# A change to a kernel

A Trainium2 kernel in raw Bass. Each change is traced through the code before it is run; then its result is given, and at the end why.

## The inputs

From the reference program:

~~~python
D_MODEL = 1024
BATCH = 1
SEQ = 1024
DEPTH = 1
CHUNK = 64
D_MIX = D_MODEL
SWA_HEADS = 8
SWA_KV_HEADS = 2
SWA_HEAD_DIM = 64
SWA_GROUP = SWA_HEADS // SWA_KV_HEADS
SWA_WIDTH = SWA_HEADS * SWA_HEAD_DIM
SWA_KV_WIDTH = SWA_KV_HEADS * SWA_HEAD_DIM
WINDOW = 128
WINDOW_CHUNKS = WINDOW // CHUNK
GLA_HEADS = 4
GLA_KEY_DIM = 64
GLA_VAL_DIM = 128
GLA_K_WIDTH = GLA_HEADS * GLA_KEY_DIM
GLA_V_WIDTH = GLA_HEADS * GLA_VAL_DIM
GLA_GATE_RANK = 16
GLA_TAU = 16.0
N_EXPERTS = 32
TOP_K = 4
D_FF_EXPERT = D_MODEL
SWIGLU_LIMIT = 7.0
SWIGLU_ALPHA = 1.702
EXPERT_BLOCK = 128
EPS = 1e-6
IN_SPLITS = (SWA_WIDTH, SWA_KV_WIDTH, SWA_KV_WIDTH, GLA_K_WIDTH, GLA_K_WIDTH, GLA_V_WIDTH, GLA_GATE_RANK, GLA_V_WIDTH)
D_IN_PROJ = sum(IN_SPLITS)
kernel_name = "hymba_gla_swa_sink_moe_adaln_block"
_drawn_inputs = setup_inputs
def setup_inputs(seed: int = 0) -> dict:
    key = jax.random.key(seed)
    ks = jax.random.split(key, 24)
    L, D, E, F = DEPTH, D_MODEL, N_EXPERTS, D_FF_EXPERT
    def nrm(k, shape, scale):
        return jax.random.normal(k, shape, jnp.float32) * scale
    return {
        "x": nrm(ks[0], (BATCH, SEQ, D), 1.0),
        "c": nrm(ks[1], (BATCH, D), 1.0),
        "norm1_g": 1.0 + nrm(ks[2], (L, D), 0.05),
        "w_ada": nrm(ks[3], (L, D, 6 * D), 0.5 * D ** -0.5),
        "b_ada": nrm(ks[4], (L, 6 * D), 0.02),
        "w_in": nrm(ks[5], (L, D, D_IN_PROJ), D ** -0.5),
        "q_norm_g": 1.0 + nrm(ks[6], (L, SWA_HEAD_DIM), 0.05),
        "k_norm_g": 1.0 + nrm(ks[7], (L, SWA_HEAD_DIM), 0.05),
        "sinks": nrm(ks[8], (L, SWA_HEADS), 0.5),
        "w_gla_gate2": nrm(ks[9], (L, GLA_GATE_RANK, GLA_K_WIDTH), GLA_GATE_RANK ** -0.5),
        "b_gla_gate": nrm(ks[10], (L, GLA_K_WIDTH), 0.1),
        "gla_norm_g": 1.0 + nrm(ks[11], (L, GLA_VAL_DIM), 0.05),
        "w_out": nrm(ks[12], (L, D_MIX, D), D_MIX ** -0.5),
        "norm2_g": 1.0 + nrm(ks[13], (L, D), 0.05),
        "w_router": nrm(ks[14], (L, D, E), D ** -0.5),
        "b_router": nrm(ks[15], (L, E), 0.01),
        "w_gate": nrm(ks[16], (L, E, D, F), D ** -0.5),
        "b_gate": nrm(ks[17], (L, E, F), 0.02),
        "w_up": nrm(ks[18], (L, E, D, F), D ** -0.5),
        "b_up": nrm(ks[19], (L, E, F), 0.02),
        "w_down": nrm(ks[20], (L, E, F, D), F ** -0.5),
        "b_down": nrm(ks[21], (L, E, D), 0.02),
    }
def setup_inputs(seed=0):
    import zlib
    import numpy as np
    out = dict(_drawn_inputs(seed))
    spreads = {}
    factors = {'norm1_g': 2.822,
     'q_norm_g': 7.469,
     'k_norm_g': 8.0,
     'sinks': 8.0,
     'b_gla_gate': 4.481,
     'gla_norm_g': 3.776,
     'b_router': 24.985,
     'b_gate': 34.066,
     'b_up': 47.561,
     'b_down': 34.093,
     'norm2_g': 3.872}
    for name, (base, spread) in spreads.items():
        noise = np.random.default_rng([zlib.crc32(name.encode()), seed]).standard_normal(out[name].shape)
        drawn = base * np.exp(spread * noise) if base else spread * noise
        out[name] = __import__('jax').numpy.asarray(drawn.astype(out[name].dtype))
    for name, factor in factors.items():
        out[name] = (out[name] * factor).astype(out[name].dtype)
    return out
~~~

## The kernel

This version passes the check below. Parts that the changes do not touch are left out, as marked.

~~~python
import math
from contextlib import ExitStack
import numpy as np
import concourse.bass as bass
from concourse import mybir
F32 = mybir.dt.float32
F32R = mybir.dt.float32r
I32 = mybir.dt.int32
U32 = mybir.dt.uint32
ALU = mybir.AluOpType
ACT = mybir.ActivationFunctionType
AX_X = mybir.AxisListType.X
P = 128
D = 1024
T = 1024
KT = D // P
NT = T // P
CH = 64
QH, KVH, HD = 8, 2, 64
GH, GK, GV = 4, 64, 128
RANK = 16
QW, KW, VW = QH * HD, KVH * HD, KVH * HD
GKW, GVW = GH * GK, GH * GV
# ... lines 24 to 27 left out
C_LR = C_GV + GVW
C_OG = C_LR + RANK
W_IN = C_OG + GVW
# ... lines 31 to 54 left out
def constants():
# ... lines 56 to 73 left out
    parts = {
        "ident": np.eye(P, dtype=np.float32),
# ... lines 76 to 94 left out
def wait(eng, sem, value):
    if isinstance(value, int) and value <= 0:
        return
    eng.wait_ge(sem, value)
# ... lines 99 to 108 left out
def build(nc, a, out):
    ctx = ExitStack()
    with ctx:
# ... lines 112 to 120 left out
        tr0, tr1, pj0, pj1, pj2, sa, s_b, gb = [
            ctx.enter_context(nc.psum_tensor(n, [P, 512], F32))
            for n in ("tr0", "tr1", "pj0", "pj1", "pj2", "sa", "s_b", "gb")]
# ... lines 124 to 139 left out
        ident = cst("ident")
# ... lines 141 to 176 left out
        yT = sb(early, "yT", [P, KT, P])
# ... lines 178 to 185 left out
        gv = sb(early, "gv", [P, GVW])
        gate = sb(early, "gate", [P, GVW])
        ge = sb(early, "ge", [P, GVW])
        y = sb(early, "y", [P, GVW])
        osq = sb(early, "osq", [P, GVW])
# ... lines 191 to 267 left out
        v_steps, v_ready = sem("v_steps"), sem("v_ready")
# ... lines 269 to 273 left out
        gqk_filled, gqk_ready, gv_filled, gv_ready = sem("gqk_filled"), sem("gqk_ready"), sem("gv_filled"), sem("gv_ready")
        og_filled, ge_ready, gate_steps, gate_ready = sem("og_filled"), sem("ge_ready"), sem("gate_steps"), sem("gate_ready")
# ... lines 276 to 278 left out
        kg_filled, kg_ready = sem("kg_filled"), sem("kg_ready")
# ... lines 280 to 283 left out
        yt_filled, yT_ready, y_stored = sem("yt_filled"), sem("yT_ready"), sem("y_stored")
# ... lines 285 to 316 left out
        def _(sp):
            sp.dma_start(c_col[:], a["c"].rearrange("b (k p) -> p (b k)", p=P),
                         allow_slow_non_contiguous=True).then_inc(c_loaded, 16)
            sp.dma_start(const[:], a["const"]).then_inc(const_loaded, 16)
            w_ada = a["w_ada"][0].rearrange("(k p) n -> p k n", p=P)
            for i in range(12):
                s = i % 3
                if i >= 3:
                    sp.wait_ge(mod_filled, i - 2)
                sp.dma_start(ada[s][:], w_ada[:, :, i * 512:(i + 1) * 512]).then_inc(ada_loaded[s], 16)
                sp.dma_start(b_row[s][:], a["b_ada"][:, i * 512:(i + 1) * 512]).then_inc(ada_loaded[s], 16)
                if i == 1:
                    sp.dma_start(n_wide[:, 0, :], a["norm1_g"].broadcast_to([P, D])).then_inc(norms_loaded, 16)
                    sp.dma_start(n_wide[:, 1, :], a["norm2_g"].broadcast_to([P, D])).then_inc(norms_loaded, 16)
            sp.dma_start(w_in[:], a["w_in"][0].rearrange("(k p) n -> p k n", p=P)).then_inc(w_in_loaded, 16)
            for s in range(3):
                sp.wait_ge(mod_taken[s], 4)
            sp.dma_start(x_in[:], a["x"][0, 0:P, :]).then_inc(x_loaded, 16)
            sp.dma_start(w_g2[:], a["w_gla_gate2"][0]).then_inc(small_loaded, 16)
            sp.dma_start(bg_wide[:], a["b_gla_gate"].broadcast_to([P, GKW])).then_inc(small_loaded, 16)
            sp.dma_start(gn_wide[:], a["gla_norm_g"].broadcast_to([P, GV])).then_inc(small_loaded, 16)
            for half in range(2):
                lo, hi = half * HD, half * HD + HD
                sp.dma_start(qk_g[lo:hi, 0:1], a["q_norm_g"].rearrange("a d -> d a"),
                             allow_slow_non_contiguous=True).then_inc(small_loaded, 16)
                sp.dma_start(qk_g[lo:hi, 1:2], a["k_norm_g"].rearrange("a d -> d a"),
                             allow_slow_non_contiguous=True).then_inc(small_loaded, 16)
                for chunk in range(2):
                    sp.dma_start(sink[lo:hi, 4 * chunk:4 * chunk + 4],
                                 a["sinks"].rearrange("a (j two) -> a two j", two=2)[:, half, :].broadcast_to([CH, 4]),
                                 allow_slow_non_contiguous=True).then_inc(small_loaded, 16)
            def load_x(n):
                sp.wait_ge(h_steps, n * 6 - 2)
                sp.dma_start(x_in[:], a["x"][0, bass.ds(n * P, P), :]).then_inc(x_loaded, 16)
            def store_y(m):
                sp.wait_ge(pv_a, m + 1)
                sp.wait_ge(pv_b, m + 1)
                sp.wait_ge(yT_ready, m + 1)
# ... lines 355 to 363 stand in the diff
            sp.dma_start(w_o[:], a["w_out"][0].rearrange("(k p) n -> p k n", p=P)).then_inc(rt_loaded, 16)
            sp.dma_start(w_r[:], a["w_router"][0].rearrange("(k p) e -> p k e", p=P)).then_inc(rt_loaded, 16)
            sp.dma_start(br_wide[:], a["b_router"].broadcast_to([P, NE])).then_inc(rt_loaded, 16)
            def load_c(t, s):
                sp.dma_start(y_in[s][:].rearrange("p k t -> p (k t)"),
                             y_dram[bass.ds(t, 1)].rearrange("a p n -> (a p) n")).then_inc(yx_loaded[s], 16)
                sp.dma_start(x_res[s][:], a["x"][0, bass.ds(t * P, P), :]).then_inc(yx_loaded[s], 16)
            sp.wait_ge(y_stored, 16 * (NT - 1))
            load_c(0, 0)
            load_c(1, 1)
            store_y(NT - 1)
            w_of = [a["w_gate"][0], a["w_up"][0], a["w_down"][0]]
            last_b = [(la_ready, NT), (y_ready, NT), (s0_ready, NT)]
            def load_w(e, b, ci):
                which, c = chunk_of(ci)
                s = ci % NRAW
                g = b * NCH + ci - NRAW + 1
                if not (isinstance(g, int) and g <= 0):
                    wait_split(sp, b, ci - NRAW, g)
                src = w_of[which]
                src = src[bass.ds(e, 1)].rearrange("a (k p) n -> p (a k) n", p=P)
                sp.dma_start(raw[s][:], src[:, :, c * WCOLS:(c + 1) * WCOLS]).then_inc(raw_loaded[s], 16)
            def wait_split(eng, b, ci, g):
                eng.wait_ge(hi_ready, g)
                apart(eng)
                bb, cc = (b, ci) if ci >= 0 else (b - 1, ci + NCH)
                on_pool = sum(1 for x in range(cc + 1) if x in POOL_CHUNKS)
                pool_count = bb * len(POOL_CHUNKS) + on_pool
                dve_count = bb * (NCH - len(POOL_CHUNKS)) + (cc + 1 - on_pool)
                if cc in POOL_CHUNKS:
                    eng.wait_ge(lo_pool, pool_count)
                else:
                    eng.wait_ge(lo_dve, dve_count)
            for sm, v in last_b:
                sp.wait_ge(sm, v)
            sp.wait_ge(y_stored, 16 * NT)
# ... lines 400 to 406 left out
            with sp.Fori(0, NT // 2 - 1) as i:
# ... lines 408 to 420 left out
            with sp.Fori(1, NE) as b:
# ... lines 422 to 425 left out
            with sp.If(further > 0):
                total = sp.value_load(blocks[0:1, 0:1], min_val=NE + 1, max_val=NE + MAXOV)
                with sp.Fori(NE, total) as b:
# ... lines 429 to 433 left out
            def residuals(dst, first):
                for t in range(NT):
                    s = t % 2
                    n = first + t
# ... lines 438 to 443 left out
                sp.wait_ge(add_steps, 2 * (first + NT))
# ... lines 445 to 465 left out
        def _(pool):
# ... lines 467 to 497 left out
            with pool.Fori(0, NT - 2) as m:
# ... lines 499 to 515 left out
            with pool.Fori(0, NT) as t:
# ... lines 517 to 541 left out
            with pool.Fori(0, n_blocks) as b:
# ... lines 543 to 554 left out
            def fetch(table, source, first):
                for j in range(NT * TOPK):
                    n = first + j
# ... lines 558 to 569 left out
        def _(act):
            act.wait_ge(c_loaded, 16)
            nc.scalar.activation(c_exp[:], c_col[:], ACT.Exp, scale=-1.0).then_inc(c_exp_ready, 1)
            for i in range(12):
# ... lines 574 to 576 left out
                nc.scalar.copy(mods[i // 2][:, (i % 2) * 512:(i % 2) * 512 + 512],
                               (pj0, pj1, pj2)[i % 3][:]).then_inc(mod_taken[i % 3], 1)
# ... lines 579 to 582 left out
            def take_hT(n):
                act.wait_ge(hT_filled, n + 1)
                nc.scalar.copy(hT[:, 0:4, :].rearrange("p k t -> p (k t)"), tr0[:]).then_inc(hT_lo, 1)
# ... lines 586 to 593 left out
            def square_k(n):
                act.wait_ge(skv_filled, n + 1)
                nc.scalar.activation(sqs[:, QW:], pj1[:, 0:KW], ACT.Square)
                nc.scalar.copy(glrT[:], pj1[0:RANK, 256:256 + P]).then_inc(skv_squared, 1)
            def take_q(n):
                act.wait_ge(qk_filled, n + 1)
                wait(act, sc_filled, n)
                nc.scalar.activation(qT[:, :, 0:QH:2, :].rearrange("p c h t -> p h c t"),
                                     tr0[0:HD, :].rearrange("p (h c t) -> p h c t", t=CH, c=2),
# ... lines 603 to 606 left out
            def take_gqk(n):
                act.wait_ge(gqk_filled, n + 1)
                wait(act, qkf_ready, n * 2)
                nc.scalar.activation(gqk[:, 0:2, :].rearrange("p c t -> p (c t)"), pj2[:, 0:2 * P], ACT.Copy,
                                     scale=GK ** -0.5)
                nc.scalar.copy(gqk[:, 2:4, :].rearrange("p c t -> p (c t)"), pj2[:, 2 * P:]).then_inc(gqk_ready, 1)
            def exp_gate(n):
                act.wait_ge(og_filled, n + 1)
                wait(act, gate_ready, n)
                nc.scalar.activation(ge[:], pj1[:], ACT.Exp, scale=-1.0).then_inc(ge_ready, 1)
# ... lines 617 to 622 left out
            def softmax_exp(m):
                act.wait_ge(max_ready, m + 1)
                for c in range(2):
                    for j in range(4):
                        nc.scalar.activation(sc[:, c, j * P:(j + 1) * P], sc[:, c, j * P:(j + 1) * P], ACT.Exp,
                                             bias=stat[:, 1, 4 * c + j:4 * c + j + 1],
                                             accum_out=stat[:, 3, 4 * c + j:4 * c + j + 1])
                nc.scalar.activation(stat[:, 4, :], stat[:, 2, :], ACT.Exp).then_inc(p_ready, 1)
            def take_pT(m):
                act.wait_ge(pt_filled, m + 1)
                wait(act, pv_filled, m)
                nc.scalar.copy(pT[:, 0, :], sa[:]).then_inc(pt_a, 1)
            def take_pv(m):
                act.wait_ge(pv_filled, m + 1)
                wait(act, y_stored, m * 16)
                v = sa[0:HD, :].rearrange("p (h q) -> p h q", q=CH)
                nc.scalar.copy(yT[0:HD, 0:4, 0:CH], v[:, 0:QH:2, :])
                nc.scalar.copy(yT[HD:P, 0:4, 0:CH], v[:, 1:QH:2, :]).then_inc(pv_a, 1)
            def factors(m, c):
                act.wait_ge(e_filled, m * 2 + c + 1)
                wait(act, qkf_ready, m * 2 + c)
                nc.scalar.activation(fac[:, 0:4, :].rearrange("p f t -> p (f t)"), gb[:], ACT.Exp)
                nc.scalar.activation(fac[:, 4:7, :].rearrange("p f t -> p (f t)"), tr1[:, 0:3 * P],
                                     ACT.Exp).then_inc(fac_ready, 1)
            def take_kg(m):
                act.wait_ge(kg_filled, m + 1)
                for chunk in range(2):
                    rows_of = slice(chunk * CH, (chunk + 1) * CH)
                    ins = nc.scalar.copy(kg[rows_of, chunk].rearrange("p c d -> p (c d)"), tr0[rows_of, 0:2 * P])
                ins.then_inc(kg_ready, 1)
            def square_o(m):
                act.wait_ge(o_filled, m + 1)
                wait(act, ro_ready, m)
                for hd in range(GH):
                    ins = nc.scalar.activation(osq[:, hd * GV:(hd + 1) * GV], sa[:, hd * GV:(hd + 1) * GV],
                                               ACT.Square, accum_out=sso[:, hd:hd + 1])
# ... lines 659 to 672 stand in the diff
                if more_tiles:
                    square_k(n)
# ... lines 675 to 690 stand in the diff
            square_q(0)
            square_k(0)
            take_q(0)
# ... lines 694 to 704 stand in the diff
            def take_h2T(t):
                act.wait_ge(h2t_filled, t + 1)
                nc.scalar.copy(h2T[:, 0:4, :].rearrange("p k t -> p (k t)"), tr0[:]).then_inc(h2t_lo, 1)
            def exp_top(t):
                act.wait_ge(top_ready, t + 1)
                nc.scalar.activation(tope[:], topf[:], ACT.Exp, accum_out=tops[:, 0:1]).then_inc(tope_ready, 1)
            square_x1(0, 0)
            square_x1(1, 1)
            take_h2T(0)
            exp_top(0)
            with act.Fori(1, NT // 2) as i:
                for s in range(2):
                    square_x1(i * 2 + s, s)
                    take_h2T(i * 2 + s - 1)
                    exp_top(i * 2 + s - 1)
            take_h2T(NT - 1)
            exp_top(NT - 1)
            act.wait_ge(slots_ready, 2)
            act.wait_ge(bias_filled, 1)
            nc.scalar.copy(b_cols[:, 0].rearrange("p k e -> p (k e)"), pj0[:, 0:KT * NE])
            nc.scalar.activation(b_cols[:, 1].rearrange("p k e -> p (k e)"), pj1[:, 0:KT * NE], ACT.Copy, bias=1.0)
            nc.scalar.copy(b_cols[:, 2].rearrange("p k e -> p (k e)"), pj2[:, 0:KT * NE]).then_inc(bias_ready, 1)
            def high_part(b, ci):
                act.wait_ge(raw_loaded[ci % NRAW], (b * (NCH // NRAW) + ci // NRAW + 1) * 16)
                if ci >= NHL:
                    act.wait_ge(m_filled, (b * NCH + ci - NHL + 1) * 2)
                elif not isinstance(b, int):
                    act.wait_ge(m_filled, (b * NCH + ci - NHL + 1) * 2)
                nc.scalar.copy(w_hi[ci % NHL][:], raw[ci % NRAW][:]).then_inc(hi_ready, 1)
            def x_high(b, q):
                act.wait_ge(xt_filled, b * 4 + q + 1)
                bank = (tr0, tr1)[q % 2]
                nc.scalar.copy(xT[:, 2 * q:2 * q + 2, 0, :],
                               bank[:, 0:2 * CAP].rearrange("p (k t) -> p k t", t=CAP)).then_inc(xt_hi, 1)
            def right_part(b, ci):
                which, pair = chunk_of(ci)
# ... lines 741 to 744 left out
                for f in range(2):
                    q = 2 * ci + f
                    act.wait_ge(m_filled, b * 24 + q + 1)
                    nc.scalar.activation((g_sb, u_sb)[which][:, f, :], (pj0, pj1, pj2, sa)[q % 4][:, CAP:2 * CAP],
# ... lines 749 to 754 left out
            def act_high(b, pair):
                act.wait_ge(av_ready, b * 4 + pair + 1)
                nc.scalar.copy(actT[:, 2 * pair:2 * pair + 2, 0, :], av_sb[:]).then_inc(act_hi, 1)
            def down_right_part(b, pair):
                wait(act, yt2_filled, b * 4)
                for f in range(2):
                    q = 16 + 2 * pair + f
                    act.wait_ge(m_filled, b * 24 + q + 1)
                    nc.scalar.activation(yT2[:, pair, f, :], (pj0, pj1, pj2, sa)[q % 4][:, CAP:2 * CAP], ACT.Identity,
                                         bias=b_now[:, 2, 2 * pair + f:2 * pair + f + 1]).then_inc(down_right, 1)
            def take_rows(b, half):
                act.wait_ge(yt2_filled, b * 4 + 2 * half + 2)
                wait(act, rows_stored, b * 32)
                nc.scalar.copy(y_out[:, 0, half * 512:half * 512 + 512], s_b[:])
                nc.scalar.copy(y_out[0:CAP2, 1, half * 512:half * 512 + 512], gb[0:CAP2, :]).then_inc(y_taken, 1)
# ... lines 770 to 821 left out
            with act.Fori(1, n_blocks) as b:
# ... lines 823 to 832 left out
        def _(dve):
# ... lines 834 to 842 left out
            for i in range(12):
# ... lines 844 to 855 left out
                if i // 2 in (1, 4):
                    which, half = i // 2, i % 2
                    dve.wait_ge(norms_loaded, 32)
                    dve.wait_ge(mod_filled, i + 1)
                    nc.vector.scalar_tensor_tensor(
                        mods[which][:, half * 512:half * 512 + 512], (pj0, pj1, pj2)[i % 3][:], 1.0,
                        n_wide[:, which // 4, half * 512:half * 512 + 512], ALU.add, ALU.mult,
# ... lines 863 to 888 left out
            def normed_qk(n):
# ... lines 890 to 895 left out
                nc.vector.tensor_tensor(qn[:, QW:].rearrange("p (h d) -> p h d", d=HD),
                                        pj1[:, 0:KW].rearrange("p (h d) -> p h d", d=HD),
                                        rq[:, QH:].unsqueeze(2).broadcast_to([P, KVH, HD]),
                                        ALU.mult).then_inc(qn_ready, 1)
            def take_v(n):
# ... lines 901 to 903 left out
                nc.vector.tensor_copy(v_a[CH:P, :], pj1[0:CH, KW:KW + VW])
                nc.vector.tensor_copy(v_b[:], pj1[:, KW:KW + VW]).then_inc(v_ready, 1)
                st.end()
            def take_qk(n):
# ... lines 908 to 910 left out
                nc.vector.tensor_scalar(qT[:, :, 1:QH:2, :].rearrange("p c h t -> p h c t"),
                                        tr0[HD:P, :].rearrange("p (h c t) -> p h c t", t=CH, c=2),
# ... lines 913 to 920 left out
            def out_gate(n):
# ... lines 922 to 926 left out
                st(nc.vector.tensor_tensor(ge[:], pj1[:], ge[:], ALU.mult))
# ... lines 928 to 932 left out
            def forget_in(n):
                st = Steps(dve, z_steps, n, 1)
                dve.wait_ge(z_filled, n + 1)
                st(nc.vector.tensor_tensor(zb[:], s_b[:, 0:GKW], bg_wide[:], ALU.add))
                nc.vector.scalar_tensor_tensor(zt[:], zb[:], -1.0, zb[:], ALU.mult, ALU.min).then_inc(z_neg, 1)
                st.end()
# ... lines 939 to 966 left out
            def take_pv(m):
# ... lines 968 to 970 left out
                nc.vector.tensor_copy(yT[0:HD, 0:4, CH:P], v[:, 0:QH:2, :])
                nc.vector.tensor_copy(yT[HD:P, 0:4, CH:P], v[:, 1:QH:2, :]).then_inc(pv_b, 1)
            def decayed(m, c):
                dve.wait_ge(fac_ready, m * 2 + c + 1)
                dve.wait_ge(gqk_ready, m + 1)
# ... lines 976 to 983 left out
            def scores_within(m, hd):
                dve.wait_ge(at_filled, m * 4 + hd + 1)
                bank = (gb, tr1)[hd % 2]
# ... lines 987 to 992 left out
                nc.vector.tensor_tensor(sc[:, hd % 2, :], bank[:], cst("mask"), ALU.mult).then_inc(at_masked, 1)
# ... lines 994 to 1006 left out
                for c in range(2):
                    ins = nc.vector.scalar_tensor_tensor(s0[:, c, :], s1[:, c, :], dec[:, c, 1:2],
                                                         s_b[:, (2 * c + 1) * GV:(2 * c + 2) * GV], ALU.mult, ALU.add)
                ins.then_inc(s0_ready, 1)
            def normed_o(m):
                dve.wait_ge(ro_ready, m + 1)
                dve.wait_ge(gate_ready, m + 1)
                wait(dve, yt_filled, m)
                for hd in range(GH):
                    ins = nc.vector.scalar_tensor_tensor(y[:, hd * GV:(hd + 1) * GV], sa[:, hd * GV:(hd + 1) * GV],
                                                         ro[:, hd:hd + 1], gate[:, hd * GV:(hd + 1) * GV],
                                                         ALU.mult, ALU.mult)
                ins.then_inc(y_ready, 1)
            def mixer_tile(m, more_tiles):
                n = m + 1
                if more_tiles:
                    take_hT(n)
                softmax_max(m)
                softmax_norm(m)
                if more_tiles:
                    heads_squared(n)
                take_pT(m)
                if more_tiles:
                    keys_squared(n)
                    normed_qk(n)
                take_pv(m)
                if more_tiles:
                    take_v(n)
                decayed(m, 0)
                if more_tiles:
                    take_qk(n)
                decayed(m, 1)
                for hd in range(GH):
                    scores_within(m, hd)
                state_mid(m)
                state_end(m)
# ... lines 1043 to 1050 stand in the diff
            keys_squared(0)
            normed_qk(0)
            take_v(0)
            take_qk(0)
            take_gv(0)
            out_gate(0)
            forget_in(0)
            forget_out(0)
            mixer_tile(0, True)
            with dve.Fori(1, NT - 1) as m:
                mixer_tile(m, True)
                apart(dve)
            mixer_tile(NT - 1, False)
            def residual(t, s):
                st = Steps(dve, x1_steps, t, 1)
                dve.wait_ge(wo_filled, t + 1)
                dve.wait_ge(yx_loaded[s], (t - s) * 16 + 32)
                if not (isinstance(t, int) and t < 2):
                    dve.wait_ge(c_stored[s], (t - s) * 16)
                lo, hi = ((pj0, pj1), (pj2, sa))[s]
                nc.vector.tensor_tensor(h2[s][:, 0:512], lo[:], g1[:, 0:512], ALU.mult)
                st(nc.vector.tensor_tensor(h2[s][:, 512:], hi[:], g1[:, 512:], ALU.mult))
                nc.vector.tensor_tensor(x_res[s][:], x_res[s][:], h2[s][:], ALU.add).then_inc(x1_ready, 1)
                st.end()
            def norm_out(t, s):
                st = Steps(dve, h2_steps, t, 1)
                dve.wait_ge(r2_ready, t + 1)
                st(nc.vector.scalar_tensor_tensor(h2[s][:], x_res[s][:], ss2[:, 1:2], gs2[:], ALU.mult, ALU.mult))
                nc.vector.tensor_tensor(h2[s][:], h2[s][:], sh2[:], ALU.add).then_inc(h2_ready, 1)
                st.end()
            def take_h2T(t):
                dve.wait_ge(h2t_filled, t + 1)
                nc.vector.tensor_copy(h2T[:, 4:8, :].rearrange("p k t -> p (k t)"), tr1[:]).then_inc(h2t_hi, 1)
            def choose(t):
                st = Steps(dve, lg_steps, t, 6)
                dve.wait_ge(lg_filled, t + 1)
# ... lines 1087 to 1108 left out
            with dve.Fori(1, NT // 2) as i:
# ... lines 1110 to 1125 left out
            st(nc.vector.tensor_copy(count[:], pj1[:, 0:NE]), False)
# ... lines 1127 to 1173 left out
            def x_low(b, q):
                dve.wait_ge(xt_hi, b * 4 + q + 1)
                bank = (tr0, tr1)[q % 2]
                nc.vector.tensor_tensor(xT[:, 2 * q:2 * q + 2, 1, :],
                                        bank[:, 0:2 * CAP].rearrange("p (k t) -> p k t", t=CAP),
# ... lines 1179 to 1184 left out
            m_banks = (pj0, pj1, pj2, sa)
# ... lines 1186 to 1248 left out
            with dve.Fori(1, n_blocks) as b:
# ... lines 1250 to 1256 left out
            def combine(w, first):
                for t in range(NT):
                    n = first + t
# ... lines 1260 to 1266 left out
                        r = rows[j % NROWS]
                        dve.wait_ge(row_loaded[j % NROWS], 16 * (j // NROWS + 1))
                        if k == 0:
                            ins = nc.vector.tensor_scalar(acc[s][:], r[:], wk, None, ALU.mult)
                        else:
                            ins = nc.vector.scalar_tensor_tensor(acc[s][:], r[:], wk, acc[s][:], ALU.mult, ALU.add)
                        ins.then_inc(row_used, 1)
                        dve.wait_ge(row_used, j + 1)
                    st(nc.vector.tensor_tensor(acc[s][:], acc[s][:], g2[:], ALU.mult))
                    dve.wait_ge(res_loaded[s], 16 * (n // 2 + 1))
                    st(nc.vector.tensor_tensor(res[s][:], res[s][:], acc[s][:], ALU.add), False)
                    st.end()
            with dve.If(further > 0):
                combine(w_over, 0)
                combine(w_main, NT)
            with dve.Else():
                combine(w_main, 0)
            dve.nop()
        @block.tensor
        def _(pe):
            pe.wait_ge(c_wide_ready, 1)
            for i in range(12):
                bank = (pj0, pj1, pj2)[i % 3]
                pe.wait_ge(ada_loaded[i % 3], (i // 3 + 1) * 32)
                wait(pe, mod_taken[i % 3], i // 3)
                nc.tensor.matmul(bank[:], cst("ones", 1), b_row[i % 3][:], start=True, stop=False)
                if i % 3 == 2:
                    pe.wait_ge(fma_ready, i // 3 + 1)
                    nc.tensor.matmul(bank[:], cst("ones"), fma[:], start=False, stop=True).then_inc(mod_filled, 1)
                    continue
                for k in range(KT):
                    ins = nc.tensor.matmul(bank[:], c_wide[:, k, :], ada[i % 3][:, k, :], start=False, stop=(k == KT - 1))
                ins.then_inc(mod_filled, 1)
            pe.wait_ge(w_in_loaded, 16)
            pe.wait_ge(small_loaded, 11 * 16)
            def transpose_h(n):
# ... lines 1303 to 1316 stand in the diff
            def project_across(bank, col, width):
                for k in range(KT):
                    ins = nc.tensor.matmul(bank, w_in[:, k, col:col + width], hT[:, k, :],
                                           start=(k == 0), stop=(k == KT - 1))
                return ins
            def project_q(n):
                pe.wait_ge(hT_lo, n + 1)
                pe.wait_ge(hT_hi, n + 1)
                wait(pe, gv_ready, n)
                project(pj0[:], C_SQ, QW).then_inc(sq_filled, 1)
            def project_kv(n):
                wait(pe, gate_ready, n)
                project(pj1[:, 0:KW + VW], C_SK, KW + VW)
                project_across(pj1[0:RANK, 256:256 + P], C_LR, RANK).then_inc(skv_filled, 1)
            def transpose_qk(n):
                pe.wait_ge(qn_ready, n * 2 + 2)
                wait(pe, pv_a, n)
                for j in range(4):
                    nc.tensor.transpose(tr0[:, j * P:(j + 1) * P], qn[:, j * P:(j + 1) * P], ident)
# ... lines 1336 to 1350 stand in the diff
                nc.tensor.matmul(s_b[:, 0:GKW], glrT[:], w_g2[:], start=True, stop=True).then_inc(z_filled, 1)
            def window_scores(m):
                pe.wait_ge(qkT_a, m + 1)
                pe.wait_ge(qkT_b, m + 1)
                pe.wait_ge(z_neg, m + 1)
                wait(pe, y_ready, m)
                for c in range(2):
                    for j in range(4):
                        ins = nc.tensor.matmul((sa, s_b)[c][:, j * P:(j + 1) * P],
                                               qT[:, c, 2 * j:2 * j + 2, :].rearrange("p h t -> p (h t)"),
                                               kTw[:, j // 2, c * CH:c * CH + P], start=True, stop=True)
                ins.then_inc(sc_filled, 1)
            def transpose_p(m):
                pe.wait_ge(p_norm, m + 1)
                for c in range(2):
                    for j in range(4):
                        ins = nc.tensor.transpose((sa, s_b)[c][:, j * P:(j + 1) * P], sc[:, c, j * P:(j + 1) * P], ident)
                ins.then_inc(pt_filled, 1)
            def window_values(m):
                pe.wait_ge(pt_a, m + 1)
                pe.wait_ge(pt_b, m + 1)
                pe.wait_ge(v_ready, m + 1)
                for c in range(2):
                    for kv in range(KVH):
                        ins = nc.tensor.matmul((sa, s_b)[c][0:HD, kv * 256:(kv + 1) * 256],
                                               (v_a, v_b)[c][:, kv * HD:(kv + 1) * HD],
                                               pT[:, c, kv * 256:(kv + 1) * 256], start=True, stop=True)
                ins.then_inc(pv_filled, 1)
            def decay_sums(m, c):
                pe.wait_ge(la_ready, m + 1)
                if c == 1:
                    pe.wait_ge(fac_ready, m * 2 + 1)
                nc.tensor.matmul(gb[:], la[:, c * P:(c + 1) * P], cst("steps")[:, 0:512], start=True, stop=True)
                nc.tensor.matmul(tr1[:, 0:3 * P], la[:, c * P:(c + 1) * P], cst("steps")[:, 512:NF * P],
                                 start=True, stop=True).then_inc(e_filled, 1)
            def transpose_kg(m):
                pe.wait_ge(qkf_ready, m * 2 + 2)
                for c in range(2):
                    ins = nc.tensor.transpose(tr0[:, c * P:(c + 1) * P], kf[:, c, 4, :], ident)
# ... lines 1390 to 1394 left out
                    if hd >= 2:
                        pe.wait_ge(at_masked, m * 4 + hd - 1)
                    for lv in range(4):
                        q_at = (2, 3, 4, 0)[lv]
                        ins = nc.tensor.matmul((gb, tr1)[hd % 2][:, lv * P:(lv + 1) * P],
                                               kf[lo:lo + GK, c, lv, :], qf[lo:lo + GK, c, q_at, :],
                                               start=True, stop=True)
                    ins.then_inc(at_filled, 1)
            def state_terms(m):
                pe.wait_ge(kg_ready, m + 1)
                pe.wait_ge(gv_ready, m + 1)
                pe.wait_ge(pv_b, m + 1)
                for c in range(2):
                    for chunk in range(2):
                        for hh in range(2):
                            ins = nc.tensor.matmul(
                                s_b[hh * GK:(hh + 1) * GK, (2 * c + chunk) * GV:(2 * c + chunk + 1) * GV],
                                kg[:, chunk, c, hh * GK:(hh + 1) * GK],
                                gv[:, (2 * c + hh) * GV:(2 * c + hh + 1) * GV],
                                start=True, stop=True)
                ins.then_inc(dl_filled, 1)
            def linear_out(m):
                pe.wait_ge(s1_ready, m + 1)
                pe.wait_ge(at_ready, m * 4 + 4)
                wait(pe, s0_ready, m)
                for hd in (0, 2, 1, 3):
                    if hd == 1:
                        ins.then_inc(even_filled, 1)
                        pe.wait_ge(even_filled, m + 1)
                    c, lo = hd // 2, (hd % 2) * GK
                    col = slice(hd * GV, (hd + 1) * GV)
                    nc.tensor.matmul(sa[:, col], at[:, hd, :], gv[:, col], start=True, stop=False, skip_group_check=True)
                    for chunk, state in enumerate((s0, s1)):
                        ins = nc.tensor.matmul(sa[chunk * CH:(chunk + 1) * CH, col],
                                               qf[lo:lo + GK, c, 1, chunk * CH:(chunk + 1) * CH],
                                               state[lo:lo + GK, c, :], start=False, stop=True, skip_group_check=True)
# ... lines 1431 to 1479 stand in the diff
                    pe.wait_ge(x1_ready, t - 1)
                banks = ((pj0, pj1), (pj2, sa))[s]
                for half in range(2):
                    for k in range(KT):
                        ins = nc.tensor.matmul(banks[half][:], y_in[s][:, k, :], w_o[:, k, half * 512:(half + 1) * 512],
                                               start=(k == 0), stop=(k == KT - 1))
                ins.then_inc(wo_filled, 1)
            def router(t, s):
                pe.wait_ge(h2_ready, t + 1)
                for k in range(KT):
                    ins = nc.tensor.transpose((tr0, tr1)[k // 4][:, (k % 4) * P:(k % 4 + 1) * P],
                                              h2[s][:, k * P:(k + 1) * P], ident)
                ins.then_inc(h2t_filled, 1)
                pe.wait_ge(h2t_lo, t + 1)
                pe.wait_ge(h2t_hi, t + 1)
                wait(pe, lg_steps, t * 6 - 5)
                for k in range(KT):
                    ins = nc.tensor.matmul(gb[:, 0:NE], h2T[:, k, :], w_r[:, k, :], start=(k == 0), stop=(k == KT - 1))
                ins.then_inc(lg_filled, 1)
            pe.wait_ge(gv_ready, NT)
            pe.wait_ge(gate_ready, NT)
            pe.wait_ge(gqk_ready, NT)
            pe.wait_ge(y_ready, NT)
            pe.wait_ge(yT_ready, NT)
            pe.wait_ge(at_masked, NT * 4)
            pe.wait_ge(rt_loaded, 48)
            project_out(0, 0)
            project_out(1, 1)
            router(0, 0)
            with pe.Fori(1, NT // 2) as i:
                project_out(i * 2, 0)
                router(i * 2 - 1, 1)
                project_out(i * 2 + 1, 1)
                router(i * 2, 0)
            router(NT - 1, 1)
            pe.wait_ge(ct_steps, CHOSEN_AT)
            nc.tensor.matmul(pj0[:, 0:NT * NE], cst("before"), chosen[:].rearrange("p t e -> p (t e)"),
                             start=True, stop=False)
            nc.tensor.matmul(pj0[:, 0:NT * NE], cst("ones"), prior[:, 0:NT, :].rearrange("p t e -> p (t e)"),
                             start=False, stop=True)
            nc.tensor.matmul(pj1[:, 0:NE], cst("ones"), prior[:, NT, :], start=True, stop=True).then_inc(rank_filled, 1)
            m_banks = (pj0, pj1, pj2, sa)
            pe.wait_ge(slots_ready, 2)
            pe.wait_ge(bias_loaded, 48)
            for j in range(3):
                for k in range(KT):
                    ins = nc.tensor.transpose(m_banks[j][:, k * NE:(k + 1) * NE], b_rows[:, j, k * P:(k + 1) * P],
                                              ident[0:NE, 0:NE])
# ... lines 1528 to 1534 left out
            def transpose_x(b, q):
# ... lines 1536 to 1540 left out
                bank = (tr0, tr1)[q % 2]
                for kk in range(2):
                    k = 2 * q + kk
                    nc.tensor.transpose(bank[:, kk * CAP:kk * CAP + P], x_got[:, 0, k * P:(k + 1) * P], ident)
                    ins = nc.tensor.transpose(bank[:, kk * CAP + P:(kk + 1) * CAP],
                                              x_got[0:CAP2, 1, k * P:(k + 1) * P], ident[0:CAP2, 0:CAP2])
                ins.then_inc(xt_filled, 1)
            def bank_free(b, q):
# ... lines 1549 to 1552 left out
                elif not isinstance(b, int):
                    pe.wait_ge(down_taken, b * 8 + q - 3)
            def products(b, ci, moving, width, ks=range(KT)):
                if ks[0] == 0:
                    split_ready(b, ci)
                for f in range(WCOLS // P):
                    q = 2 * ci + f
                    if ks[0] == 0:
                        bank_free(b, q)
                    bank = m_banks[q % 4]
                    both = bank[:, 0:2 * CAP].rearrange("p (two t) -> p two t", two=2)[:, :, 0:width]
                    cols = slice(f * P, (f + 1) * P)
                    for k in ks:
                        nc.tensor.matmul(both, w_hi[ci % NHL][:, k, cols], moving[:, k, :, 0:width],
                                         start=(k == 0), stop=(k == KT - 1), skip_group_check=True)
                        ins = nc.tensor.matmul(bank[:, 0:width], w_lo[ci % NHL][:, k, cols], moving[:, k, 0, 0:width],
                                               start=False, stop=(k == KT - 1), skip_group_check=True)
                    if ks[-1] == KT - 1:
                        ins.then_inc(m_filled, 1)
            def transpose_rows(b, pair):
# ... lines 1573 to 1575 left out
                for f in range(2):
                    col = ((pair % 2) * 2 + f) * P
                    nc.tensor.transpose(s_b[:, col:col + P], yT2[:, pair, f, 0:P], ident)
                    ins = nc.tensor.transpose(gb[0:CAP2, col:col + P], yT2[:, pair, f, P:CAP], ident)
                ins.then_inc(yt2_filled, 1)
            def all_products(b, width, before=None):
                for ci in range(8):
                    products(b, ci, xT, width)
# ... lines 1584 to 1586 left out
                products(b, 8, actT, width, range(KT - 2))
                products(b, 9, actT, width, range(KT - 2))
                pe.wait_ge(act_lo, b * 4 + 4)
                products(b, 8, actT, width, range(KT - 2, KT))
                transpose_x(b + 1, 0)
                transpose_x(b + 1, 1)
                products(b, 9, actT, width, range(KT - 2, KT))
                transpose_x(b + 1, 2)
                products(b, 10, actT, width)
                transpose_x(b + 1, 3)
                transpose_rows(b, 0)
                products(b, 11, actT, width)
# ... lines 1599 to 1605 left out
            with pe.Fori(1, n_blocks) as b:
# ... lines 1607 to 1633 left out
~~~

## The check

Each version is built for the chip and then run in the instruction-level simulator with its race detector on. The run must end, and the outputs must be finite and agree with the reference within bounds. A version can fail by a data race, a semaphore race, a deadlock, NaN or inf, wrong values, a read of memory that it has not written, or a refusal by the build. The simulator fills memory that was never written with NaN and refuses most reads of bytes that still belong to an earlier tile.

## Change 1, to the kernel above

~~~diff
--- before.py
+++ after.py
@@ -355,9 +355,11 @@
                 sp.dma_start(y_dram[bass.ds(m, 1)].rearrange("a p n -> (a p) n"),
                              yT[:].rearrange("p k t -> p (k t)")).then_inc(y_stored, 16)
             load_x(1)
-            with sp.Fori(0, NT - 2) as m:
-                load_x(m + 2)
+            load_x(2)
+            with sp.Fori(0, NT - 3) as m:
+                load_x(m + 3)
                 store_y(m)
+            store_y(NT - 3)
             store_y(NT - 2)
             sp.wait_ge(og_filled, NT)
             sp.wait_ge(z_filled, NT)
@@ -659,14 +661,16 @@
                 ins.then_inc(so_ready, 1)
             def take_yT(m):
                 act.wait_ge(yt_filled, m + 1)
-                nc.scalar.copy(yT[:, 4:8, :].rearrange("p k t -> p (k t)"), tr0[:]).then_inc(yT_ready, 1)
-            def mixer_tile(m, more_tiles, more_x):
+                nc.scalar.copy(yT[:, 4:8, :].rearrange("p k t -> p (k t)"), pj2[:]).then_inc(yT_ready, 1)
+            def mixer_tile(m, more_tiles, more_x, first=False):
                 n = m + 1
                 if more_tiles:
                     take_hT(n)
                 softmax_exp(m)
                 if more_tiles:
                     square_q(n)
+                if not first:
+                    take_yT(m - 1)
                 if more_x:
                     square_x(n + 1)
                 take_pT(m)
@@ -675,16 +679,14 @@
                 take_pv(m)
                 factors(m, 0)
                 if more_tiles:
+                    take_gqk(n)
                     take_q(n)
                 factors(m, 1)
-                if more_tiles:
-                    take_gqk(n)
                 take_kg(m)
                 square_o(m)
                 if more_tiles:
                     exp_gate(n)
                     softplus(n)
-                take_yT(m)
             square_x(0)
             take_hT(0)
             square_x(1)
@@ -694,11 +696,12 @@
             take_gqk(0)
             exp_gate(0)
             softplus(0)
-            mixer_tile(0, True, True)
+            mixer_tile(0, True, True, True)
             with act.Fori(1, NT - 2) as m:
                 mixer_tile(m, True, True)
             mixer_tile(NT - 2, True, False)
             mixer_tile(NT - 1, False, False)
+            take_yT(NT - 1)
             def square_x1(t, s):
                 act.wait_ge(x1_ready, t + 1)
                 nc.scalar.activation(h2[s][:], x_res[s][:], ACT.Square, accum_out=ss2[:, 0:1]).then_inc(ss2_ready, 1)
@@ -1043,8 +1046,8 @@
                 normed_o(m)
                 if more_tiles:
                     take_gv(n)
+                    forget_in(n)
                     out_gate(n)
-                    forget_in(n)
                     forget_out(n)
             take_hT(0)
             heads_squared(0)
@@ -1303,14 +1306,14 @@
                 pe.wait_ge(h_steps, n * 6 + 6)
                 wait(pe, qkT_a, n)
                 wait(pe, qkT_b, n)
-                wait(pe, yT_ready, n - 1)
+                wait(pe, kg_ready, n - 1)
                 wait(pe, at_masked, (n - 1) * 4)
                 for k in range(KT):
                     ins = nc.tensor.transpose((tr0, tr1)[k // 4][:, (k % 4) * P:(k % 4 + 1) * P],
                                               h[:, k * P:(k + 1) * P], ident)
                 ins.then_inc(hT_filled, 1)
-            def project(bank, col, width):
-                for k in range(KT):
+            def project(bank, col, width, ks=range(KT)):
+                for k in ks:
                     ins = nc.tensor.matmul(bank, hT[:, k, :], w_in[:, k, col:col + width],
                                            start=(k == 0), stop=(k == KT - 1))
                 return ins
@@ -1336,15 +1339,19 @@
                 nc.tensor.transpose(sa[:, 0:P], qn[:, QW:], ident).then_inc(qk_filled, 1)
             def project_gqk(n):
                 wait(pe, gqk_ready, n)
+                wait(pe, yT_ready, n - 1)
                 for j in range(4):
                     ins = project_across(pj2[:, j * P:(j + 1) * P], C_GQ + j * P, P)
                 ins.then_inc(gqk_filled, 1)
             def project_gv(n):
                 pe.wait_ge(qn_ready, n * 2 + 2)
                 project(pj0[:], C_GV, GVW).then_inc(gv_filled, 1)
-            def project_og(n):
-                pe.wait_ge(v_ready, n + 1)
-                project(pj1[:], C_OG, GVW).then_inc(og_filled, 1)
+            def project_og(n, half):
+                if half == 0:
+                    pe.wait_ge(v_ready, n + 1)
+                    project(pj1[:], C_OG, GVW, range(KT // 2))
+                else:
+                    project(pj1[:], C_OG, GVW, range(KT // 2, KT)).then_inc(og_filled, 1)
             def forget(n):
                 pe.wait_ge(skv_squared, n + 1)
                 wait(pe, s0_ready, n)
@@ -1431,49 +1438,55 @@
                 ins.then_inc(o_filled, 1)
             def transpose_y(m):
                 pe.wait_ge(y_ready, m + 1)
+                pe.wait_ge(gqk_ready, min(m + 2, NT) if isinstance(m, int) else m + 2)
                 for j in range(4):
-                    ins = nc.tensor.transpose(tr0[:, j * P:(j + 1) * P], y[:, j * P:(j + 1) * P], ident)
+                    ins = nc.tensor.transpose(pj2[:, j * P:(j + 1) * P], y[:, j * P:(j + 1) * P], ident)
                 ins.then_inc(yt_filled, 1)
-            def mixer_tile(m, more_tiles):
+            def mixer_tile(m, more_tiles, first=False):
                 n = m + 1
                 if more_tiles:
                     transpose_h(n)
                 window_scores(m)
                 if more_tiles:
                     project_q(n)
+                if not first:
+                    transpose_y(m - 1)
                 transpose_p(m)
                 if more_tiles:
                     project_kv(n)
                 window_values(m)
                 decay_sums(m, 0)
                 if more_tiles:
+                    project_gqk(n)
                     transpose_qk(n)
-                    project_gqk(n)
                 decay_sums(m, 1)
+                if more_tiles:
+                    project_gv(n)
                 transpose_kg(m)
-                if more_tiles:
-                    project_gv(n)
                 linear_scores(m)
                 state_terms(m)
-                if not more_tiles:
+                if more_tiles:
+                    project_og(n, 0)
+                else:
                     pe.wait_ge(pv_a, m + 1)
                 linear_out(m)
                 if more_tiles:
-                    project_og(n)
+                    project_og(n, 1)
                     forget(n)
-                transpose_y(m)
             transpose_h(0)
             project_q(0)
             project_kv(0)
             transpose_qk(0)
             project_gqk(0)
             project_gv(0)
-            project_og(0)
+            project_og(0, 0)
+            project_og(0, 1)
             forget(0)
-            mixer_tile(0, True)
+            mixer_tile(0, True, True)
             with pe.Fori(1, NT - 1) as m:
                 mixer_tile(m, True)
             mixer_tile(NT - 1, False)
+            transpose_y(NT - 1)
             def project_out(t, s):
                 pe.wait_ge(yx_loaded[s], (t - s) * 16 + 32)
                 if not (isinstance(t, int) and t < 2):
~~~

### Trace

1. The hunks, in order.
 - SP: `load_x(2)` is hoisted, the loop becomes `Fori(0, NT - 3)` with `load_x(m + 3)`, and `store_y(NT - 3)` is added. It touches x_in, yT, y_dram, `h_steps` and `y_stored`.
 - ACT `take_yT`: the source moves from tr0 to pj2.
 - ACT `mixer_tile`: `take_yT(m - 1)` now follows `square_q`, unless `first`.
 - ACT `mixer_tile`: `take_gqk(n)` moves from after `factors(m, 1)` to before `take_q(n)`, and `take_yT(m)` leaves the end of the tile.
 - ACT tail: `mixer_tile(0, True, True, True)` and a final `take_yT(NT - 1)`.
 - DVE: `forget_in(n)` precedes `out_gate(n)`. It touches s_b, zb, zt, ge and pj1.
 - PE `transpose_h`: the wait on `yT_ready` n-1 becomes `kg_ready` n-1. `project` gains `ks`.
 - PE `project_gqk`: adds a wait on `yT_ready` n-1. `project_og` is split into halves.
 - PE `transpose_y`: writes pj2 and waits `gqk_ready`. The tile order changes, with `transpose_y` one tile late.

2. SP loop. The trips are m = 0..4, loading x tiles 3..7 and storing y 0..4; then stores 5 and 6 follow, and store 7 stays after `load_c`. At m=0, `load_x(3)` waits `h_steps` 16, which is step 4 of h tile 2. That tile's squares come from ACT `square_x(2)` in tile 0. `store_y(0)` then waits `yT_ready` 1, set in ACT tile 1. ACT `take_pv(1)` waits `y_stored` 16 and comes after `take_yT(0)` in that same tile. Does `square_x(3)`, which sits between them, starve? Its load is issued before `store_y(0)`, so it does not. The last trip m=4 waits `h_steps` 40, h tile 6. The Pool lines that compute h are left out, but these waits form no cycle of their own.

3. pj2 sharing. Does `transpose_y(m)` overwrite gqk data? `pe.wait_ge(gqk_ready, min(m + 2, NT) ...)` for m=0 asks 2, so `take_gqk(1)` has read pj2. Does `project_gqk(2)` overwrite y? It waits `yT_ready` 1, so tile 0's y is taken. For the last, `transpose_y(7)` has no direct wait on `yT_ready` 7. However, `store_y(6)` waits `yT_ready` 7, ACT `take_pv(7)` waits `y_stored` 112, and PE in tile 7 executes `pe.wait_ge(pv_a, m + 1)` before `linear_out(7)`. That chain orders it.

4. tr0. With y gone from tr0, the last reader before `transpose_h(n)` is `take_kg(n-2)`. `wait(pe, kg_ready, n - 1)` counts exactly that one, and `qkT_a`/`qkT_b` cover the transposed q.

5. ACT order around `take_gqk`. The new lines in tile m are `factors(m, 0)`, `take_gqk(n)`, `take_q(n)`, `factors(m, 1)`. `take_gqk(n)` begins with `act.wait_ge(gqk_filled, n + 1)` and the unchanged `wait(act, qkf_ready, n * 2)`. With n = m+1, that asks for `qkf_ready` 2m+2. Who brings the count there?
 - `factors(m, c)` waits `qkf_ready` m*2+c before overwriting fac, and `transpose_kg(m)` waits m*2+2 before reading kf for both c. So the count rises by one per (m, c), once the factors of that c have been used.
 - `decayed(m, c)` opens with `dve.wait_ge(fac_ready, m * 2 + c + 1)`. The incrementing line itself lies in the left-out 976 to 983 (or on another engine), but the products for c=1 need fac of c=1.
 - `fac_ready` 2m+2 is raised only by the last line of `factors(m, 1)`.

6. First trip, m=0, n=1, with numbers. `take_gqk(0)` in the prologue waits `qkf_ready` 0, which `wait` skips; `gqk_ready` becomes 1. In tile 0 `factors(0, 0)` waits `e_filled` 1 and sets `fac_ready` 1. DVE `decayed(0, 0)` needs `fac_ready` 1 and `gqk_ready` 1, both there, so `qkf_ready` becomes 1.

 ACT then reaches `take_gqk(1)`. PE `project_gqk(1)` needs `gqk_ready` 1 and skips `yT_ready` 0, so `gqk_filled` reaches 2. ACT's next wait asks `qkf_ready` 2, and the count is 1. DVE proceeds to `take_qk(1)`, with its wait lines left out; PE `transpose_qk(1)` can supply qn. `decayed(0, 1)` then waits `fac_ready` 2. That count comes from `factors(0, 1)`, which stands behind the blocked `take_gqk(1)` on ACT.

7. Could anything else break the ring? The Trainium skill states that the ScalarE queue is strict FIFO, so `factors(0, 1)` cannot pass the blocked instruction. PE reaches `decay_sums(0, 1)`, whose `fac_ready` 1 is met, and goes on to `transpose_kg(0)`, which waits `qkf_ready` 2 as well. In the old order `factors(m, 1)` came first, so the 2m+2 wait could be met. Could `qkf_ready` rise by two for c=0? Then four per tile would let `factors(1, 0)`, which waits 2, and `transpose_kg(1)`, which waits 4, run on tile 0's counts; the printed waits only fit one per c. The ring stands: ACT waits on DVE's second decay, DVE waits on ACT's second factors.

8. Remaining places. DVE: `forget_in(n)` waits `z_filled` n+1, and PE `forget(n)` needs `skv_squared` and `s0_ready` n, both earlier than `out_gate(n)`, so the swap makes no cycle. `project_og` halves: k=0 starts and k=7 stops in pj1, with `linear_out` in sa between them. The bits are cleared per bank, and another bank's start does not touch pj1. ACT and DVE read the result only after `og_filled`, raised at half 1. `y` reuse: `normed_o(m)` waits `yt_filled` m, raised by `transpose_y(m-1)` earlier in PE tile m.

9. Weighing. The bank moves and late y transposes are ordered. The one fault found is the hoisted `take_gqk(n)`, whose `qkf_ready` n*2 wait depends on `factors(m, 1)` queued behind it. It is met in the very first mixer tile on every schedule, before any output. The forecast is a deadlock.

Verdict before the run: it deadlocks (chance of passing: 3 in 100).

### Result

The version deadlocked.

~~~text
DeadlockException: Deadlock detected!
simulate(): machine quiescent with 42 timeline(s) still parked — deadlock:
  core 0 I-1464: parked on SemWait { wait: SyncWait { sync_type: semaphore, id: 165, ant_name: Some("qkf_ready"), wait_mode: sem_ge_imm, wait_value: Some(2), wait_reg: None }, receive_overhead_ns: 8 }
  core 0 I-2433: parked on SemWait { wait: SyncWait { sync_type: semaphore, id: 164, ant_name: Some("fac_ready"), wait_mode: sem_ge_imm, wait_value: Some(2), wait_reg: None }, receive_overhead_ns: 11 }
  core 0 I-4166: parked on SemWait { wait: SyncWait { sync_type: semaphore, id: 165, ant_name: Some("qkf_ready"), wait_mode: sem_ge_imm, wait_value: Some(2), wait_reg: None }, receive_overhead_ns: 29 }
[cut]
~~~

## Trying a fix

Step 6 found this fault. In the message I-1464 and I-4166 wait for `qkf_ready` 2, and I-2433 for `fac_ready` 2; these fit `take_gqk(1)`, `transpose_kg(0)` and `decayed(0, 1)`. The repair returns `take_gqk(n)` behind `factors(m, 1)`; its wait must stay, because it guards gqk.

~~~diff
--- before.py
+++ after.py
@@ -680,7 +680,8 @@
                 factors(m, 0)
                 if more_tiles:
-                    take_gqk(n)
                     take_q(n)
                 factors(m, 1)
+                if more_tiles:
+                    take_gqk(n)
                 take_kg(m)
                 square_o(m)
~~~

ACT now raises `fac_ready` 2m+2 before it waits for `qkf_ready` 2m+2, so the second decay can run. `take_q(n)` stays before `factors(m, 1)`, which keeps the reads of tr0 ahead of `transpose_kg(m)`. The late `transpose_y` still finds `gqk_ready` m+1 from the previous tile, and `project_gqk(n)` finds `yT_ready` m. The remaining risk is a race in the moved banks or left-out Pool waits that the deadlock hid; the printed waits order these banks. Chance of passing: 88 in 100.

The patched version passed the check.

The patch cures the fault: `take_gqk(n)` asks for its count after `factors(m, 1)` has been issued. It gives up one part of the change, the ACT hoist of `take_gqk(n)`; on PE `project_gqk(n)` stays ahead of `transpose_qk(n)`. That gqk needs the guard rests on left-out lines of `decayed`. The printed waits order pj2; for tr0 and pj1 the order also rests on left-out lines of `take_q`, `take_qk` and `out_gate`. The patched version was not run on a chip.

## Why change 1 failed

The deciding rule comes from the code's counts and from the Trainium skill (PSUM page), which states that ScalarE's queue is strict FIFO. Before the change, `take_gqk(n)` stood after `factors(m, 1)`; that order let the same wait be met. A chip would hang too (not run): the skill's hang guide lists unsatisfiable semaphore waits as a cause.

The trace in hindsight. The forecast of a deadlock was right, and steps 5 to 7 decided it; they hold. Step 6 has one slip beside the point: `transpose_qk(1)` does not supply qn, it reads the qn that DVE's `normed_qk` wrote and supplies its transpose in tr0 and sa. Step 5's "the count rises by one per (m, c)" rested on left-out lines 976 to 983, and step 6's passage through `take_qk(1)` on left-out waits; the deadlock agrees with both. Step 8's claim that DVE reads pj1 only after `og_filled` also rested on left-out lines of `out_gate`. The run of the patched version showed no fault from the pj2 sharing, the split `project_og` or the late `transpose_y`.

To carry over. When a block is moved earlier on an in-order engine queue, compute the count its wait asks for and check that no increment needed to reach it depends on an instruction now queued behind it on the same engine.
